# A change to a kernel

A Trainium2 kernel in raw Bass. Each change is traced through the code before it is run; then its result is given, and at the end why.

## The inputs

From the reference program:

~~~python
D_MODEL = 1024
BATCH = 1
SEQ = 256
DEPTH = 2
CTX_LEN = 256
GRID_W = 64
EPS = 1e-6
MLA_HEADS = 4
MLA_Q_RANK = 256
MLA_KV_RANK = 128
MLA_NOPE = 64
MLA_ROPE = 32
MLA_V = 64
ROPE_BASE = 10000.0
Q_BLOCK = 128
NA_HEADS = 4
NA_DIM = 64
NA_KR = 8
NA_KC = 16
ML_HEADS = 4
ML_QK = 64
ML_V = 128
ML_CHUNK = 128
N_EXPERTS = 16
D_EXPERT = 1024
EC_FACTOR = 2
MLA_W = MLA_HEADS * MLA_V
NA_W = NA_HEADS * NA_DIM
ML_W = ML_HEADS * ML_V
IN_SIZES = (MLA_Q_RANK, MLA_KV_RANK, MLA_ROPE,
            NA_W, NA_W, NA_W,
            ML_HEADS * ML_QK, ML_HEADS * ML_QK, ML_W, ML_W, 4 * ML_HEADS,
            3 * D_MODEL)
D_IN = sum(IN_SIZES)
kernel_name = 'hybrid_mla_natten_mlstm_ecmoe_diffusion'
_drawn_inputs = setup_inputs
def setup_inputs(seed: int = 0) -> dict:
    key = jax.random.key(seed)
    ks = iter(jax.random.split(key, 32))
    nrm = lambda shape, scale: jax.random.normal(next(ks), shape, jnp.float32) * scale
    L, D = DEPTH, D_MODEL
    f_bias = jnp.linspace(3.0, 6.0, ML_HEADS)
    gate_base = jnp.concatenate([jnp.zeros(ML_HEADS), f_bias, jnp.zeros(ML_HEADS), f_bias])
    return {
        'x': nrm((BATCH, SEQ, D), 1.0),
        'c': nrm((BATCH, D), 1.0),
        'ctx': nrm((BATCH, CTX_LEN, D), 1.0),
        'c_ctx': nrm((D,), 1.0),
        'w_mod': nrm((L, D, 6 * D), 0.5 * D ** -0.5),
        'b_mod': nrm((L, 6 * D), 0.02),
        'g_pre1': 1.0 + nrm((L, D), 0.02),
        'g_post1': 1.0 + nrm((L, D), 0.02),
        'g_pre2': 1.0 + nrm((L, D), 0.02),
        'g_post2': 1.0 + nrm((L, D), 0.02),
        'w_in': nrm((L, D, D_IN), D ** -0.5),
        'g_q': 1.0 + nrm((L, MLA_Q_RANK), 0.02),
        'g_kv': 1.0 + nrm((L, MLA_KV_RANK), 0.02),
        'w_uq': nrm((L, MLA_Q_RANK, MLA_HEADS, MLA_NOPE + MLA_ROPE), MLA_Q_RANK ** -0.5),
        'w_ukv': nrm((L, MLA_KV_RANK, MLA_HEADS, MLA_NOPE + MLA_V), MLA_KV_RANK ** -0.5),
        'rpb': nrm((L, NA_HEADS, 2 * NA_KR - 1, 2 * NA_KC - 1), 0.1),
        'b_ml_gates': gate_base + nrm((L, 4 * ML_HEADS), 0.1),
        'g_ml': 1.0 + nrm((L, ML_W), 0.02),
        'w_br_mla': nrm((L, MLA_W, D), MLA_W ** -0.5),
        'w_br_na': nrm((L, NA_W, D), NA_W ** -0.5),
        'w_br_ml': nrm((L, ML_W, D), ML_W ** -0.5),
        'w_out': nrm((L, D, D), D ** -0.5),
        'w_router': nrm((L, D, N_EXPERTS), D ** -0.5),
        'w_e1': nrm((L, N_EXPERTS, D, D_EXPERT), D ** -0.5),
        'w_e3': nrm((L, N_EXPERTS, D, D_EXPERT), D ** -0.5),
        'w_e2': nrm((L, N_EXPERTS, D_EXPERT, D), D_EXPERT ** -0.5),
    }
def setup_inputs(seed=0):
    import zlib
    import numpy as np
    out = dict(_drawn_inputs(seed))
    spreads = {}
    factors = {'g_post2': 3.091, 'g_q': 7.716, 'g_kv': 2.715, 'rpb': 5.281}
    for name, (base, spread) in spreads.items():
        noise = np.random.default_rng([zlib.crc32(name.encode()), seed]).standard_normal(out[name].shape)
        drawn = base * np.exp(spread * noise) if base else spread * noise
        out[name] = jnp.asarray(drawn.astype(out[name].dtype))
    for name, factor in factors.items():
        out[name] = (out[name] * factor).astype(out[name].dtype)
    return out
~~~

## The kernel

This version passes the check below. Parts that the changes do not touch are left out, as marked.

~~~python
from contextlib import ExitStack
import numpy as np
import concourse.bass as bass
from concourse import mybir
F32 = mybir.dt.float32
ALU = mybir.AluOpType
ACT = mybir.ActivationFunctionType
AX = mybir.AxisListType
P = 128
D = 1024
KD = D // P
CTX = 256
SEQ = 256
T = CTX + SEQ
EPS = 1e-6
NEG = -1e30
GRID_W = 64
HEADS = 4
Q_RANK = 256
NOPE = 64
ROPE = 32
QK = NOPE + ROPE
NA_KR, NA_KC = 8, 16
RPB_R, RPB_C = 2 * NA_KR - 1, 2 * NA_KC - 1
ML_V = 128
N_EXP = 16
CAP = 32
GROUP = P // CAP
SLOTS = 8
SLOT = 2048
BLK = SLOT // KD
# ... lines 32 to 34 left out
def rope_table():
# ... lines 36 to 38 left out
    inv = (np.float32(10000.0) ** (-np.arange(nf, dtype=np.float32) / np.float32(nf))).astype(np.float32)
    ang = (pos[:, None, :] * inv[None, :, None]).astype(np.float32)
    cos = np.repeat(np.cos(ang)[:, None], 2, 1).reshape(ROPE, SEQ)
    sin = np.stack([-np.sin(ang), np.sin(ang)], 1).reshape(ROPE, SEQ)
    return np.stack([cos, sin], 1).astype(np.float32)
class Layer:
    def __init__(self, n):
# ... lines 46 to 49 left out
        self.tq = slice(self.t0, T)
        self.nt = len(self.chunks)
        self.ns = len(self.streams)
        self.units = [(kind, 2 * hp + i, t) for kind in ("mla", "na") for hp in range(HEADS // 2) for t in self.chunks
                      for i in range(2)]
        self.pairs = [(h, d) for h in range(HEADS) for d in range(2)]
        self.M = CAP * self.ns
        self.NT = P // self.M
        self.NW = D // self.NT
UNITS0, PAIRS0 = 32, 8
LAYER0 = dict(
    params_mg=16, params=64, wgp_ready=1, wuqr_ready=1, v_ones=1, rel_loaded=16 * 2 * HEADS, rel_mm=1, rel_turned=1, rel_ready=1,
# ... lines 62 to 68 stand in the diff
    x_post1=4, x_post2=4, logit_parts=4, lgT_ready=4, logits=4, logits_used=4, lg_shift=1, lg_exp=1, aff_ready=1, affT_tr=1, rank_ready=1, rank_tr=1,
    hot_ready=16, rows_scaled=16, weighted=4, gathered=16, gt_tr=4, gt_ready=4, xs_lat=8, xs_ctx=8, silu=N_EXP,
    hid_ready=N_EXP, hid_tr=N_EXP, hidT_ready=N_EXP, y_taken=N_EXP,
    scattered=32, ya_added=33,
)
def before(name, l):
    return LAYER0[name] * l
# ... lines 76 to 94 left out
            loads += [("mod", *MOD_GROUPS[o], k) for o, k in mods_first(layer, step)]
        if 1 <= jp < KD // 2 - 1:
            loads += [("branch", layer, jp + 1)]
    loads += [("out", layer, nb) for nb in range(D // BLK)]
    return loads
def ring_loads(layer):
# ... lines 101 to 107 stand in the diff
    turn = 0
    for name in 2 * PROJECTIONS:
        if name[:2] in ("nq", "nk", "nv"):
            b = 7
        elif name[:4] == "gate" and name[4] != "_":
            b = 6 + int(name[4]) % 2
# ... lines 114 to 120 left out
def pj_index(l, name):
    return l * len(PROJECTIONS) + PROJECTIONS.index(name)
# ... lines 123 to 166 left out
def backbone(nc, x, c, ctx, c_ctx, w_mod, b_mod, g_pre1, g_post1, g_pre2, g_post2, w_in, g_q, g_kv, w_uq, w_ukv,
             rpb, b_ml_gates, g_ml, w_br_mla, w_br_na, w_br_ml, w_out, w_router, w_e1, w_e3, w_e2, rope, out):
    with ExitStack() as stack:
# ... lines 170 to 172 left out
        def sem(name):
            if name not in sems:
                sems[name] = stack.enter_context(nc.semaphore(name))
            return sems[name]
# ... lines 177 to 192 left out
        wuq = sb("wuq", 2, HEADS, QK + ROPE)
# ... lines 194 to 198 left out
        vcol = sb("vcol", 32)
# ... lines 200 to 208 left out
        arena = sb("arena", ARENA)
        def view(at, *dims):
            n = int(np.prod(dims))
            assert at + n <= ARENA, (at, dims)
            v = arena[:, at:at + n]
            if len(dims) == 1:
                return v
            names = "abcde"[:len(dims)]
            return v.rearrange(f"p ({' '.join(names)}) -> p {' '.join(names)}",
                               **{k: d for k, d in zip(names, dims)})
        hT = view(0, KD, T)
        mT = view(4096, HEADS, T)
# ... lines 221 to 226 left out
        sgo = view(14352, HEADS, T)
        mv1 = view(10240, 4, HEADS, ML_V + 1)
        hml = view(12304, 4, HEADS, ML_V)
# ... lines 230 to 232 left out
        R3 = view(21008, 3, T)
        gcol = view(22544, 4, 64)
        enm = view(22800, 4, 64)
        xn1 = view(12304, 4, D)
        junk1 = view(19968, D)
        cq = view(10240, 2, T)
# ... lines 239 to 260 stand in the diff
        G1 = view(18432, 2, D)
        tmp1 = view(20480, D)
        junk_y = view(12288, D)
        hots, Srs, Sgs = ([view(19968 + 512 * b, 2, 2, P), view(19200 + 256 * b, 1, 2, P)] for b in range(3))
        mod4_acc = [view(at, 512) for at in (13312, 13824, 21504, 22912)]
        XTs = [view(8192, 4, KD, P), view(6144, 4, KD, P)]
        XSTs = [[view(8192 + 2048 * b, KD, GROUP, 64) for b in range(2)],
                [view(8192 + 1024 * b, KD, GROUP, 32) for b in range(2)]]
# ... lines 269 to 276 left out
        affT = view(22144, SEQ)
        lgT = view(22400, T)
        wk = [view(22400 + 256 * b, SEQ) for b in range(2)]
        GT = view(22400, 2, SEQ)
        msk = view(22912, SEQ)
        csum = view(23168, SEQ)
        pmT = view(23424, 2, 32)
        shl = view(23488, 2, N_EXP)
        wuq_flat = wuq.rearrange("p k h e -> p (k h e)")
        wrs = wuq_flat[:, 0:512].rearrange("p (s k e) -> p s k e", s=2, k=KD)
        wsh = wuq_flat[:, 512:768].rearrange("p (s k e) -> p s k e", s=2, k=KD)
        ps = stack.enter_context(nc.psum_tensor("ps", [P, 8, 512], F32))
        COL_C, COL_GQ, COL_GKV, COL_GML = 0, 16, 20, 22
# ... lines 290 to 302 left out
        used = sem("weights_used")
# ... lines 304 to 306 left out
        def _(sp):
            sp.dma_start(vrow[0:8, :], c.rearrange("a (k p) -> (a k) p", p=P)).then_inc(small, 16)
            sp.dma_start(vrow[8:16, :], c_ctx.rearrange("(k p) -> k p", p=P)).then_inc(small, 16)
            sp.dma_start(vrow[16:20, :], g_q.rearrange("l (k p) -> (l k) p", p=P)).then_inc(small, 16)
            sp.dma_start(vrow[20:22, :], g_kv).then_inc(small, 16)
            sp.dma_start(vrow[22:30, :], g_ml.rearrange("l (k p) -> (l k) p", p=P)).then_inc(small, 16)
            sp.dma_start(rope_t[64:96, :, :], rope).then_inc(small, 16)
            for s, src in ((1, x), (0, ctx)):
                sp.dma_start(X[:, 2 * s:2 * s + 2, :], src.rearrange("a (c p) d -> p (a c) d", p=P)).then_inc(sem("x_loaded"), 16)
            def spare_free(l, name):
                if name[:3] == "mix" and name[3:].isdigit():
                    sp.wait_ge(sem("mg_branch"), before("mg_branch", l) + 24)
                    if l == 0:
                        sp.wait_ge(sem("mod_part"), 2 * KD + 4 + int(name[3:]) + 1)
                elif name == "ctx_rows":
                    sp.wait_ge(sem("n1_xn"), before("n1_xn", l) + 4)
                elif name == "mixer_consts":
                    sp.wait_ge(sem("roped"), before("roped", l) + 1)
                    sp.wait_ge(sem("proj_ready"), pj_index(l, "v3") + 1)
                elif name == "old_rows":
# ... lines 327 to 333 stand in the diff
                    sp.wait_ge(sem("x_post1"), before("x_post1", l) + layers[l].nt)
                elif name == "yg":
                    sp.wait_ge(sem("n2_rstd"), before("n2_rstd", l) + layers[l].nt)
                    sp.wait_ge(sem("mod_summed"), 3)
                elif name == "xst1":
                    sp.wait_ge(sem("logit_parts"), before("logit_parts", l) + layers[l].nt)
                else:
                    sp.wait_ge(sem("wo_ready"), before("wo_ready", l) + 4 * layers[l].nt)
            def load(n, dst, src):
                if isinstance(SLOT_OF[n], str):
                    spare_free(0 if n < BASE[1] else 1, SLOT_OF[n])
                elif PREVIOUS[n] is not None:
                    sp.wait_ge(used, PREVIOUS[n] + 1)
                sp.dma_start(dst, src).then_inc(landed(n), 16)
            for l in range(2):
                n_ring, n_expert = BASE[l], BASE[l] + len(ring_loads(l))
                for (kind, lw, *a), j in issue_order(l):
                    if kind == "mod4":
                        sp.wait_ge(sem("mg_branch"), 24)
                        if a[0] >= 4:
                            sp.wait_ge(sem("mod_part"), 2 * KD + a[0] - 3)
                        g = MOD_GROUPS[4][1]
                        sp.dma_start(spare_slots[f"mix{a[0] % 4}"], w_mod[1, a[0] * P:(a[0] + 1) * P, g * SLOT:(g + 1) * SLOT])\
# ... lines 357 to 359 left out
                    if kind == "branch":
                        jp = a[0]
                        if jp < 2:
                            sp.wait_ge(sem("attn_score"), before("attn_score", l) + len(layers[l].units) // 2 + 1)
                        else:
                            sp.wait_ge(sem("mg_branch"), before("mg_branch", l) + 6 * (jp - 1))
                        cols = slice(jp * BLK, (jp + 1) * BLK)
                        for k0, w in ((0, w_br_mla), (2, w_br_na), (4, w_br_ml)):
                            k1 = k0 + w.shape[1] // P
# ... lines 369 to 384 left out
            for s in range(2):
                sp.wait_ge(sem("x_post2"), before("x_post2", 1) + s + 1)
                sp.dma_start(out[0, s * P:(s + 1) * P, :], X[:, 2 + s, :]).then_inc(sem("out_stored"), 16)
            sp.wait_ge(sem("out_stored"), 32)
        @block.gpsimd
        def _(pool):
# ... lines 391 to 400 left out
            def params_mla(l):
                for k in range(2):
                    pool.dma_start(wuq[:, k, :, 0:QK], w_uq[l, k * P:(k + 1) * P, :, :]).then_inc(sem("params"), 16)
# ... lines 404 to 476 left out
            def gates_weights(l):
# ... lines 478 to 481 left out
                for d in range(2):
                    for f in range(2):
                        at = (2 * d + f) * HEADS
                        own(pool.tensor_copy(gate_sum[:, f, d, 0:HEADS], sum4[:, at:at + HEADS]))
                pool.nop().then_inc(sem("wgp_ready"), 1)
            def rope_weights(l):
# ... lines 488 to 492 left out
                pool.nop().then_inc(sem("wuqr_ready"), 1)
# ... lines 494 to 497 left out
            def rel_bias(l):
                pool.wait_ge(sem("sc_ready"), before("sc_ready", l) + HEADS)
                for r in range(2):
                    for h in range(HEADS):
                        at = ((l * HEADS + h) * RPB_R + NA_KR - 1 - 2 - r) * RPB_C + NA_KC - GRID_W
                        src = bass.AP(rpb.tensor, at, [[1, GRID_W], [RPB_C, 6], [1, GRID_W]])
                        pool.dma_start(BT[64 * r:64 * r + 64, h, :, :], src).then_inc(sem("rel_loaded"), 16)
                pool.wait_ge(sem("rel_turned"), before("rel_turned", l) + 1)
                half = NA_KC // 2
# ... lines 507 to 515 left out
            for l in range(2):
                for f in range(2):
                    for d in range(2):
                        p0 = 64 * f + 32 * d
                        at = (2 * d + f) * HEADS
# ... lines 521 to 531 left out
            def router_weights(l):
                pool.wait_ge(sem("router_loaded"), 64 * (l + 1))
                pool.wait_ge(sem("mod_col"), 6 if l else 3)
                pool.wait_ge(sem("proj_ready"), pj_index(l, "q3") + 1)
# ... lines 536 to 543 left out
            for l, L in enumerate(layers):
# ... lines 545 to 552 left out
                for g in range(GROUPS):
# ... lines 554 to 563 left out
                    if g == 0:
                        pool.wait_ge(used, expert_load(l, 1, 1, 3) + 1 if l == 0 else expert_load(l, 0, 2, 3) + 1)
# ... lines 566 to 572 left out
        def _(pe):
            taken = [0]
            def next_slot():
                n = taken[0]
                taken[0] += 1
                pe.wait_ge(landed(n), 16 * USE[n])
                return w_slot(n)
            def transpose(o, i, n):
                return pe.transpose(o, i, ident[0:n, 0:n])
            def mod_product(o, k):
# ... lines 583 to 586 left out
                mm.then_inc(used, 1)
# ... lines 588 to 591 left out
                    pe.wait_ge(sem("mod_part"), KD * (o - 2) + k + 1)
# ... lines 593 to 604 left out
                        pe.wait_ge(sem("mod_part"), KD * (o - 1))
# ... lines 606 to 647 left out
            slot_done = [False]
            def project(l, name, o, pairs, release=False):
                i = pj_index(l, name)
                assert i == pj[0]
                pj[0] += 1
                if BANK_USED_BY[i] is not None:
                    pe.wait_ge(sem("proj_taken"), BANK_USED_BY[i] + 1)
                for k, (a, b) in enumerate(pairs):
                    mm = pe.matmul(o(ps[:, PROJECTION_BANK[i], :]), a, b, start=k == 0, stop=k == len(pairs) - 1)
                    if k == 0 and slot_done[0]:
                        mm.then_inc(used, 1)
                        slot_done[0] = False
                mm.then_inc(sem("proj_ready"), 1)
                slot_done[0] |= release
            def blk(w, n=BLK):
                return w[:, 0:KD * n].rearrange("p (k n) -> p k n", k=KD)
            def feature_major(l, name, w, j, tok, release):
                project(l, name, lambda b: b[:, tok],
                        [(w[:, k, j * P:(j + 1) * P], hT[:, k, tok]) for k in range(KD)], release)
# ... lines 667 to 669 left out
            for l, L in enumerate(layers):
                tq = L.tq
# ... lines 672 to 689 left out
                def parts_of(name, stationary, ready):
# ... lines 691 to 693 left out
                    if BANK_USED_BY[i] is not None:
                        pe.wait_ge(sem("proj_taken"), BANK_USED_BY[i] + 1)
# ... lines 696 to 706 left out
                pe.wait_ge(sem("proj_taken"), pj_index(l, "gate_parts") + 1)
# ... lines 708 to 724 left out
                pe.wait_ge(sem("proj_taken"), pj[0])
# ... lines 726 to 774 left out
                feature_major(l, "ckv", w, 0, slice(0, T), False)
                parts_of("kr_parts", lambda k: w[:, k, P:P + ROPE], False)
                slot_done[0] = True
                w_cq = blk(next_slot())
                for j in range(2):
                    feature_major(l, f"cq{j}", w_cq, j, tq, j == 1)
                i = pj_index(l, "kr")
                assert i == pj[0]
                pj[0] += 1
                pe.wait_ge(sem("proj_taken"), pj_index(l, "kr_parts") + 1)
                pe.wait_ge(sem("proj_taken"), BANK_USED_BY[i] + 1)
                pe.matmul(ps[64:96, PROJECTION_BANK[i], :], sum4[:, :], kr_parts, start=True, stop=True).then_inc(used, 1)
                slot_done[0] = False
                pe.matmul(ps[96:128, PROJECTION_BANK[i], 0:SEQ], sum4_turned[:, :], kr_parts[:, CTX:T], start=True, stop=True)\
                    .then_inc(sem("proj_ready"), 1)
                pe.wait_ge(sem("proj_taken"), pj_index(l, "ckv") + 1)
                project(l, "ckv_sum", lambda b: b[:, :], [(ones[:, :], sq[:, 2, :])])
                pe.wait_ge(sem("proj_taken"), pj_index(l, "cq1") + 1)
                project(l, "cq_sum", lambda b: b[:, tq], [(ones[:, :], sq[:, k, tq]) for k in range(2)])
                pe.wait_ge(sem("rel_loaded"), before("rel_loaded", l) + 2 * HEADS * 16)
                pe.wait_ge(sem("num_used"), before("num_used", l) + len(L.pairs) * L.nt // 2)
                bt = BT.rearrange("p h d c -> p (h d c)")
# ... lines 797 to 829 stand in the diff
                def score(i):
                    kind, h, t = L.units[i]
                    nkey = T if t >= 2 else CTX
                    if i >= 2:
                        pe.wait_ge(sem("attn_exp"), before("attn_exp", l) + i - 1)
                    p0 = 64 * (h % 2)
                    if kind == "mla":
                        a, b = qT[0:QK, h, t * P:(t + 1) * P], kT[0:QK, h, 0:nkey]
# ... lines 838 to 840 left out
                def turn(i):
# ... lines 842 to 846 left out
                    for j in range(nk_):
                        mm = transpose(ps[:, 2 + i % 2, j * P:(j + 1) * P], Pa[i % 2][:, j * P:(j + 1) * P], P)
                    mm.then_inc(sem("attn_tr"), 1)
                def values(i):
                    kind, h, t = L.units[i]
                    nk_ = 4 if t >= 2 else 2
                    v = vM if kind == "mla" else nv
# ... lines 854 to 856 left out
                    for j in range(nk_):
                        for b in range(2):
                            mm = pe.matmul(ps[64 * b:64 * b + 64, 4 + i // 2 % 2, 0:P], v[:, j, (h + b) * 64:(h + b + 1) * 64],
                                           PT[b][:, j * P:(j + 1) * P], start=j == 0, stop=j == nk_ - 1)
                    mm.then_inc(sem("attn_v"), 1)
                def gate_products(n0, n1):
                    for n in range(n0, n1):
                        f, k = divmod(n, KD)
                        g = pj_index(l, f"gate{f}")
                        if n % (2 * KD) == 0:
                            gate_w[0] = blk(next_slot())
                        if k == 0:
                            assert g == pj[0]
                            pj[0] += 1
                            if BANK_USED_BY[g] is not None:
                                pe.wait_ge(sem("proj_taken"), BANK_USED_BY[g] + 1)
                        mm = pe.matmul(ps[:, PROJECTION_BANK[g], tq], gate_w[0][:, k, (f % 2) * P:(f % 2 + 1) * P], hT[:, k, tq],
# ... lines 874 to 882 stand in the diff
                    if i < nu:
                        score(i)
                    if i < nu:
                        gate_products(6 * KD * i // nu, 6 * KD * (i + 1) // nu)
                    if 1 <= i <= nu:
# ... lines 888 to 891 left out
                pe.wait_ge(sem("proj_taken"), pj[0])
                pe.nop().then_inc(used, 1)
                u = 0
                for jp in range(KD // 2):
                    wb = branches[jp % 2]
                    pe.wait_ge(sem(f"branch_landed_{jp % 2}"), 48 * (2 * l + jp // 2 + 1))
                    for m in range(3):
                        if jp:
                            wg = blk(next_slot())
                        for half in range(2):
                            if u >= 3:
                                pe.wait_ge(sem("mg_used"), before("mg_used", l) + u - 2)
                            cols = slice(half * P, (half + 1) * P)
# ... lines 905 to 909 left out
                            k0, src = ((0, aT["mla"]), (2, aT["na"]), (4, mT))[m]
                            nk_ = 4 if m == 2 else 2
                            freed = 0
                            for k in range(nk_):
# ... lines 914 to 917 left out
                                if freed and k == nk_ - 2:
                                    mm.then_inc(used, freed)
                            mm.then_inc(sem("mg_branch"), 1)
# ... lines 921 to 933 left out
                pe.wait_ge(sem("merged"), before("merged", l) + KD)
                wo = [blk(next_slot()) for nb in range(D // BLK)]
                o = 0
                for t in L.chunks:
                    for nb in range(D // BLK):
                        if o >= 6:
                            pe.wait_ge(sem("wo_taken"), before("wo_taken", l) + o - 5)
                        for k in range(KD):
                            mm = pe.matmul(ps[:, o % 6, 0:BLK], merged[:, k, t * P:(t + 1) * P], wo[nb][:, k, :],
                                           start=k == 0, stop=k == KD - 1)
                            if k == 0 and t == L.chunks[-1] and nb:
                                mm.then_inc(used, 1)
# ... lines 946 to 953 left out
                pe.nop().then_inc(used, 1)
# ... lines 955 to 981 left out
                def logit_sums(j):
                    t = L.chunks[j]
                    at = (t % 2 * L.ns + L.streams.index(t // 2)) * N_EXP
# ... lines 985 to 997 left out
                    pe.wait_ge(sem("mod_part"), 3 * KD)
# ... lines 999 to 1041 left out
                def scatter(g):
# ... lines 1043 to 1045 left out
                    for o in range(NB_):
                        si, c2, half = o // 4, (o // 2) % 2, o % 2
# ... lines 1048 to 1051 left out
                def expert_in(e, m):
                    for q in range(4):
# ... lines 1054 to 1069 left out
                        mm.then_inc(used, 1)
# ... lines 1071 to 1075 left out
                def expert_out(e):
# ... lines 1077 to 1079 left out
                    for q in range(4):
# ... lines 1081 to 1087 left out
                        mm.then_inc(used, 1)
                gather(0)
                for e in range(N_EXP + 1):
# ... lines 1091 to 1094 left out
                    g, at = divmod(e, GROUP)
# ... lines 1096 to 1116 left out
        def _(act):
# ... lines 1118 to 1127 left out
            def exp_ln():
                act.preload_act_table_set("natural_log_exp_and_others")
# ... lines 1130 to 1137 left out
            def norm_ctx(l, which, dst):
                n = f"n{which}"
                sc, sh = ((SC1, SH1), (SC2, SH2))[which - 1]
                for k in range(KD):
                    act.wait_ge(sem(f"{n}_tr"), before(f"{n}_tr", l) + k + 1)
                    act.activation(dst[:, k, 0:CTX], ps[:, k % 2, 0:CTX], ACT.Identity, bias=mod_col(l, sh, k, 0),
                                   scale=mod_col(l, sc, k, 0)).then_inc(sem(f"{n}_ctx"), 1)
            pj = [0]
            def bank(l, name):
                i = pj_index(l, name)
                assert i == pj[0]
                pj[0] += 1
                act.wait_ge(sem("proj_ready"), i + 1)
                return ps[:, PROJECTION_BANK[i], :]
            def took(ins):
                ins.then_inc(sem("proj_taken"), 1)
            def took_plain(o, i, func=ACT.Copy, scale=1.0):
                took(act.activation(o, i, func, scale=scale))
# ... lines 1156 to 1164 left out
            for l, L in enumerate(layers):
                tq, nt = L.tq, L.nt
# ... lines 1167 to 1172 left out
                if l == 0:
                    for k in range(KD):
                        act.wait_ge(sem("n1_tr"), k + 1)
                        copy(hT[:, k, 0:CTX], ps[:, k % 2, 0:CTX]).then_inc(sem("raw_ctx"), 1)
# ... lines 1177 to 1225 left out
                for t in L.chunks:
                    for h in range(HEADS):
# ... lines 1228 to 1232 left out
                b = bank(l, "ckv")
                copy(ckv, b)
                took(act.activation(sq[:, 2, :], b, ACT.Square))
                took_plain(kr_parts, bank(l, "kr_parts"))
                for c2 in range(2):
                    b = bank(l, f"cq{c2}")
                    copy(cq[:, c2, tq], b[:, tq])
                    took(act.activation(sq[:, c2, tq], b[:, tq], ACT.Square))
                b = bank(l, "kr")
                copy(kT[64:96, :, 0:CTX], b[64:96, 0:CTX].rearrange("p (a t) -> p a t", a=1).to_broadcast([32, HEADS, CTX]))
                copy(kr_a, b[64:96, CTX:T])
                took(copy(kr_b, b[96:128, 0:SEQ]))
                for j, (name, n_) in ((1, ("ckv_sum", P)), (0, ("cq_sum", Q_RANK))):
                    b = bank(l, name)
# ... lines 1247 to 1267 stand in the diff
                    if i >= 2:
                        act.wait_ge(sem("attn_v"), before("attn_v", l) + i // 2)
                    copy(PT[i % 2][:, 0:n_], ps[:, 2 + i % 2, 0:n_]).then_inc(sem("attn_pt"), 1)
                nu = len(L.units)
                for i in range(nu + 1):
                    if i < nu:
                        n_ = T if L.units[i][2] >= 2 else CTX
# ... lines 1275 to 1277 left out
                        act.activation(Pa[i % 2][:, 0:n_], ps[:, i % 2, 0:n_], ACT.Exp, bias=stat[:, 32 + i % 2:33 + i % 2],
# ... lines 1279 to 1281 left out
                    for f in range(6):
                        if i < nu and gate_step(f, nu) == i:
                            took_plain(early[f][:, tq], bank(l, f"gate{f}")[:, tq])
                act.wait_ge(sem("attn_o"), before("attn_o", l) + nu // 2)
                act.wait_ge(sem("proj_taken"), pj[0])
                for u in range(24):
# ... lines 1288 to 1292 left out
                    act.activation(sg_m[u % 3][:, tq], src[:, tq], ACT.Sigmoid).then_inc(sem("mg_sig"), 1)
# ... lines 1294 to 1296 left out
                def gate_rows_taken(which, G):
                    for si, s in enumerate(L.streams):
                        for half in range(2):
                            act.wait_ge(sem(f"g{which}_ready"), before(f"g{which}_ready", l) + 2 * si + half + 1)
                            copy(G[:, s, 512 * half:512 * half + 512], ps[:, gate_bank(which, 2 * si + half), :]).then_inc(sem(f"g{which}_taken"), 1)
# ... lines 1302 to 1370 left out
                for e in range(N_EXP + 1):
                    if e < N_EXP:
                        act.wait_ge(used, expert_load(l, e, 0, 3) + 1)
# ... lines 1374 to 1379 left out
                    g, at = divmod(e, GROUP)
# ... lines 1381 to 1397 left out
        def _(dve):
# ... lines 1399 to 1403 left out
            def mod_row(o):
# ... lines 1405 to 1408 left out
                else:
                    dve.wait_ge(used, mod_loaded(o))
                dve.wait_ge(sem("mod_rows_ready"), o + 1)
                own(dve.tensor_tensor(dst, ps[:, 6, :], b_row[:, :], ALU.add))
                dve.scalar_tensor_tensor(out=dst, in0=dst, scalar=one_add[:, g:g + 1], in1=g_row[:, :],
                                         op0=ALU.add, op1=ALU.mult).then_inc(sem("mod_row"), 1)
# ... lines 1415 to 1419 left out
                    dve.wait_ge(sem("mod_part"), done_)
# ... lines 1421 to 1428 left out
                ins.then_inc(sem("mod_part"), 1)
# ... lines 1430 to 1433 left out
                dve.wait_ge(sem("mod_part"), 2 * KD + k)
# ... lines 1435 to 1441 left out
                ins.then_inc(sem("mod_part"), 1)
            def norm_rows(l, which, j, t, dst):
# ... lines 1444 to 1448 left out
                dve.tensor_scalar(a, b, stat[:, t:t + 1], None, ALU.mult).then_inc(sem(f"{n}_xn"), 1)
            def norm_lat(l, which, hdst):
                n = f"n{which}"
                sc, sh = ((SC1, SH1), (SC2, SH2))[which - 1]
                for k in range(KD):
                    dve.wait_ge(sem(f"{n}_tr"), before(f"{n}_tr", l) + k + 1)
                    dve.tensor_scalar(hdst[:, k, CTX:T], ps[:, 2 + k % 2, 0:SEQ], mod_col(l, sc, k, 1), mod_col(l, sh, k, 1),
                                      ALU.mult, ALU.add).then_inc(sem(f"{n}_lat"), 1)
            dve.wait_ge(sem("consts_ready"), 1)
            for l, L in enumerate(layers):
                tq, nt = L.tq, L.nt
                for t in range(4):
                    norm_rows(l, 1, t, t, xn1)
                if l == 0:
                    for k in range(KD):
                        dve.wait_ge(sem("n1_tr"), k + 1)
                        dve.tensor_copy(hT[:, k, CTX:T], ps[:, 2 + k % 2, 0:SEQ]).then_inc(sem("raw_lat"), 1)
# ... lines 1466 to 1475 left out
                dve.wait_ge(sem("proj_taken"), pj_index(l, "gate_rows") + 1)
                fg = slice(64, 128)
                dve.scalar_tensor_tensor(out=rA[fg, :], in0=rF[fg, :], scalar=-1.0, in1=rF[fg, :],
                                         op0=ALU.mult, op1=ALU.max).then_inc(sem("abs_f"), 1)
# ... lines 1480 to 1559 left out
                dve.tensor_tensor(hv, hv, rb, ALU.mult).then_inc(sem("hn_ready"), 1)
                dve.wait_ge(small, 16 * 6)
                cos, sin = rope_t[64:96, 0, :], rope_t[64:96, 1, :]
                dve.wait_ge(sem("proj_taken"), pj_index(l, "kr") + 1)
                own(dve.tensor_tensor(kr_a, kr_a, cos, ALU.mult))
                own(dve.tensor_tensor(kr_b, kr_b, sin, ALU.mult))
                def heads(a):
                    return a.rearrange("p (a t) -> p a t", a=1).to_broadcast([32, HEADS, SEQ])
                dve.tensor_tensor(kT[64:96, :, CTX:T], heads(kr_a), heads(kr_b), ALU.add)
                dve.wait_ge(sem("proj_taken"), pj_index(l, "cq_sum") + 1)
                for c2 in range(2):
                    at = COL_GQ + 2 * l + c2
                    dve.scalar_tensor_tensor(out=cq[:, c2, tq], in0=cq[:, c2, tq], scalar=vcol[:, at:at + 1],
                                             in1=rs2[0][:, tq], op0=ALU.mult, op1=ALU.mult)
                dve.scalar_tensor_tensor(out=ckv, in0=ckv, scalar=vcol[:, COL_GKV + l:COL_GKV + l + 1],
                                         in1=rs2[1], op0=ALU.mult, op1=ALU.mult).then_inc(sem("lowrank_ready"), 1)
# ... lines 1576 to 1593 stand in the diff
                    dve.wait_ge(sem("attn_score"), before("attn_score", l) + i + 1)
                    if kind == "na" and t >= 2:
                        d0 = 2 - 2 * (t - 2)
                        loc = ps[:, i % 2, CTX:T]
                        dve.wait_ge(sem("rel_ready"), before("rel_ready", l) + 1)
                        own(dve.tensor_tensor(loc, loc, BT[:, h, d0:d0 + 4, :].rearrange("p d c -> p (d c)"), ALU.add))
                    dve.tensor_reduce(stat[:, 32 + i % 2:33 + i % 2], ps[:, i % 2, 0:n_], AX.X, ALU.max, negate=True)\
                        .then_inc(sem("attn_max"), 1)
                def normalise(i):
                    n_ = T if L.units[i][2] >= 2 else CTX
                    dve.wait_ge(sem("attn_exp"), before("attn_exp", l) + i + 1)
                    own(dve.reciprocal(stat[:, 36 + i % 2:37 + i % 2], stat[:, 34 + i % 2:35 + i % 2]))
                    dve.tensor_scalar(Pa[i % 2][:, 0:n_], Pa[i % 2][:, 0:n_], stat[:, 36 + i % 2:37 + i % 2], None, ALU.mult)\
# ... lines 1607 to 1620 left out
                for u in range(24):
                    jp, m, half = u // 6, (u // 2) % 3, u % 2
                    dst = merged[:, 2 * jp + half, tq]
                    dve.wait_ge(sem("mg_sig"), before("mg_sig", l) + u + 1)
                    dve.wait_ge(sem("mg_branch"), before("mg_branch", l) + u + 1)
                    if m == 0:
                        dve.tensor_tensor(dst, sg_m[u % 3][:, tq], ps[:, 3 + u % 3, tq], ALU.mult).then_inc(sem("mg_used"), 1)
                    else:
# ... lines 1629 to 1632 left out
                        if m == 2:
                            ins.then_inc(sem("merged"), 1)
                            dve.wait_ge(sem("merged"), before("merged", l) + 2 * jp + half + 1)
# ... lines 1636 to 1659 left out
                def logits_of(j):
# ... lines 1661 to 1665 left out
                    dve.scalar_tensor_tensor(out=lg[:, a, :], in0=ps[:, 3 + 4 * (j % 2), a * N_EXP:(a + 1) * N_EXP],
                                             scalar=stat[:, t:t + 1], in1=shl[:, si, :],
                                             op0=ALU.mult, op1=ALU.add).then_inc(sem("logits_used"), 1)
# ... lines 1669 to 1693 left out
                dve.tensor_tensor(af, lgs, per_token(60), ALU.mult).then_inc(sem("aff_ready"), 1)
# ... lines 1695 to 1709 left out
                def one_hot(g):
# ... lines 1711 to 1713 left out
                    for si in range(ns):
                        for c2 in range(2):
                            at = si * N_EXP + GROUP * g
# ... lines 1717 to 1733 left out
                def scatter_add(g):
                    for o in range(NB_):
                        si, c2, half = o // 4, (o // 2) % 2, o % 2
# ... lines 1737 to 1740 left out
                for e in range(N_EXP + 1):
                    g, at = divmod(e, GROUP)
# ... lines 1743 to 1748 left out
                    if e < N_EXP:
                        dve.wait_ge(sem("silu"), before("silu", l) + e + 1)
                        dve.wait_ge(used, expert_load(l, e, 1, 3) + 1)
                        dve.tensor_tensor(hids[l][:, 0:NW], sghs[l][:, 0:NW], ps[:, 1, 0:NW], ALU.mult)\
                            .then_inc(sem("hid_ready"), 1)
                    if e:
                        ee = (e - 1) % GROUP
                        dve.wait_ge(used, expert_load(l, e - 1, 2, 3) + 1)
                        for j in range(4):
                            si, at = y_piece(L, j)
# ... lines 1759 to 1811 left out
~~~

## The check

Each version is built for the chip and then run in the instruction-level simulator with its race detector on. The run must end, and the outputs must be finite and agree with the reference within bounds. A version can fail by a data race, a semaphore race, a deadlock, NaN or inf, wrong values, a read of memory that it has not written, or a refusal by the build. The simulator fills memory that was never written with NaN and refuses most reads of bytes that still belong to an earlier tile.

## Change 1, to the kernel above

~~~diff
--- before.py
+++ after.py
@@ -62,7 +62,7 @@
     n1_rstd=4, n1_xn=4, n1_tr=KD, n1_lat=KD, n1_ctx=KD, n2_rstd=4, router_scaled=1, shift_ready=1, xt_lo=4, xt_hi=4, xt_act=4, xt_dve=4,
     abs_f=1, log1p=1, rows_ready=1, rows_tr=1, cols_ready=1, sc_ready=HEADS, nm_ready=PAIRS0, e1_ready=4 * PAIRS0,
     exp_done=4 * PAIRS0, p_ready=PAIRS0, num_ready=2 * PAIRS0, num_used=2 * PAIRS0, head_rstd=1, hn_ready=1,
-    hm_tr=HEADS, mlstm_out=HEADS, lowrank_ready=1, roped=1,
+    hm_tr=HEADS, mlstm_out=HEADS, hm_taken=HEADS, lowrank_ready=1, roped=1,
     attn_score=UNITS0, attn_max=UNITS0, attn_exp=UNITS0, attn_p=UNITS0, attn_tr=UNITS0, attn_pt=UNITS0,
     attn_v=UNITS0 // 2, attn_o=UNITS0 // 2, mg_gate=18, mg_sig=24, mg_branch=24, mg_used=24, merged=KD,
     wo_ready=16, wo_taken=16, g1_ready=4, g1_taken=4, g2_ready=4, g2_taken=4, post1_rstd=4, post2_rstd=4,
@@ -101,7 +101,7 @@
     return [w for w in weight_loads(layer) if w[0] != "branch"]
 PROJECTIONS = ["gate_parts", "mq0", "gate_rows", "mq1", "mk0", "mk1", *(f"mv{h}{t}" for h in range(2) for t in range(4)),
       "nq0", "nq1", "nk0", "nk1", *(f"nv{t}" for t in range(4)), "ckv", "kr_parts", "cq0", "cq1", "kr", "ckv_sum", "cq_sum",
-      *(f"mo{h}" for h in range(HEADS)), "k0", "k1", *(f"v{t}" for t in range(4)), *(f"q{h}" for h in range(HEADS)),
+      "mo0", "mo1", *(f"q{h}" for h in range(HEADS)), "k0", "k1", *(f"v{t}" for t in range(4)), "mo2", "mo3",
       *(f"gate{f}" for f in range(6))]
 PROJECTION_BANK, BANK_USED_BY = [], []
 def _assign_banks():
@@ -239,22 +239,22 @@
         ckv = view(11264, T)
         sq = view(21520, 3, T)
         rs2 = [view(11776, T), view(23056, T)]
-        qT = view(14352, HEADS, T)
+        qT = view(12304, HEADS, T)
         kT = view(16400, HEADS, T)
-        vM = view(21520, 4, HEADS * 64)
+        vM = view(22544, 4, HEADS * 64)
         krt = view(9728, 2, SEQ)
         kr_a, kr_b = (krt[64:96, b, :] for b in range(2))
-        qrt = view(12800, HEADS, SEQ)
+        qrt = view(21520, HEADS, SEQ)
         nq = view(18448, 2, T)
         nk = view(19472, 2, T)
         nv = view(20496, 4, HEADS * 64)
-        early = [view(at, T) for at in (10240, 10752, 11264, 13824, 22544, 23056)]
+        early = [view(at, T) for at in (10240, 10752, 11264, 11776, 21520, 22032)]
         BT = view(8192, HEADS, 6, GRID_W)
-        Pa = [view(11776 + 512 * b, T) for b in range(2)]
-        PT = [view(12800 + 512 * b, T) for b in range(2)]
-        branches = [view(14336 + SLOT * b, SLOT).rearrange("p (k n) -> p k n", k=KD) for b in range(2)]
+        Pa = [view(14352 + 512 * b, T) for b in range(2)]
+        PT = [view(15376 + 512 * b, T) for b in range(2)]
+        branches = [view(12304 + 4096 * b, SLOT).rearrange("p (k n) -> p k n", k=KD) for b in range(2)]
         merged = view(8192, KD, T)
-        sg_m = [view(12288 + 512 * b, T) for b in range(3)]
+        sg_m = [view(14352 + 512 * b, T) for b in range(3)]
         tmp_m = view(20480, T)
         mod_acc = [view(20992, SLOT), view(18432, SLOT)]
         Ym = view(14336, 4, D)
@@ -327,7 +327,7 @@
                     sp.wait_ge(sem("mod_tr"), 6)
                 elif name == "ya0":
                     if l:
-                        sp.wait_ge(sem("mg_branch"), before("mg_branch", l) + 18)
+                        sp.wait_ge(sem("merged"), before("merged", l) + KD)
                     else:
                         sp.wait_ge(sem("x_post1"), 2)
                 elif name in ("ya1", "gains"):
@@ -797,33 +797,32 @@
                 for b in range(3):
                     mm = pe.matmul(ps[:, 4 + b, :], flip[:, :], bt[:, 512 * b:512 * b + 512], start=True, stop=True)
                 mm.then_inc(sem("rel_mm"), 1)
-                for half in range(2):
-                    w = blk(next_slot())
-                    for j in range(2):
-                        feature_major(l, f"mo{2 * half + j}", w, j, tq, j == 1)
+                pe.wait_ge(sem("hn_ready"), before("hn_ready", l) + 1)
+                pe.wait_ge(sem("rel_turned"), before("rel_turned", l) + 1)
                 def turn_heads(hs):
                     for h in hs:
                         if h >= 2:
-                            pe.wait_ge(sem("mlstm_out"), before("mlstm_out", l) + h - 1)
+                            pe.wait_ge(sem("hm_taken"), before("hm_taken", l) + h - 1)
                         for t in L.chunks:
                             mm = transpose(ps[:, 4 + h % 2, t * P:(t + 1) * P], hml[:, t, h, :], P)
-                            if slot_done[0]:
-                                mm.then_inc(used, 1)
-                                slot_done[0] = False
                         mm.then_inc(sem("hm_tr"), 1)
-                pe.wait_ge(sem("hn_ready"), before("hn_ready", l) + 1)
-                pe.wait_ge(sem("rel_turned"), before("rel_turned", l) + 1)
                 turn_heads((0, 1))
+                w = blk(next_slot())
+                for j in range(2):
+                    feature_major(l, f"mo{j}", w, j, tq, j == 1)
+                    if j == 0:
+                        turn_heads((2, 3))
                 pe.wait_ge(sem("lowrank_ready"), before("lowrank_ready", l) + 1)
+                pe.wait_ge(sem("wuqr_ready"), before("wuqr_ready", l) + 1)
+                for h in range(HEADS):
+                    project(l, f"q{h}", lambda b: b[:, tq], [(wuq[:, k, h, :], cq[:, k, tq]) for k in range(2)])
                 for hp in range(HEADS // 2):
                     project(l, f"k{hp}", lambda b: b[:, :], [(wukv[:, 0, hp * P:(hp + 1) * P], ckv[:, :])])
                 for t in range(4):
                     project(l, f"v{t}", lambda b: b[:, 0:256], [(ckv[:, t * P:(t + 1) * P], wukv[:, 1, :])])
-                turn_heads((2, 3))
-                pe.wait_ge(sem("wuqr_ready"), before("wuqr_ready", l) + 1)
-                for h in range(HEADS):
-                    project(l, f"q{h}", lambda b: b[:, tq], [(wuq[:, k, h, :], cq[:, k, tq]) for k in range(2)])
-                pe.wait_ge(sem("mlstm_out"), before("mlstm_out", l) + HEADS)
+                w = blk(next_slot())
+                for j in range(2):
+                    feature_major(l, f"mo{2 + j}", w, j, tq, j == 1)
                 pe.wait_ge(sem("proj_taken"), pj[0])
                 pe.wait_ge(sem("roped"), before("roped", l) + 1)
                 pe.wait_ge(sem("rel_turned"), before("rel_turned", l) + 1)
@@ -874,9 +873,10 @@
                                        start=k == 0, stop=k == KD - 1, skip_group_check=True)
                         if k == KD - 1:
                             mm.then_inc(sem("proj_ready"), 1)
-                        if n and n % (2 * KD) == 0:
+                        if n % (2 * KD) == 0:
                             mm.then_inc(used, 1)
                 gate_w = [None]
+                slot_done[0] = False
                 nu = len(L.units)
                 pe.wait_ge(sem("rel_turned"), before("rel_turned", l) + 1)
                 for i in range(nu + 2):
@@ -1247,21 +1247,24 @@
                     cols = tq if j == 0 else slice(0, T)
                     own(act.activation(rs2[j][:, cols], b[:, cols], ACT.Ln, bias=eps_t[:, 0:1], scale=1.0 / n_))
                     took(act.activation(rs2[j][:, cols], rs2[j][:, cols], ACT.Exp, scale=-0.5))
+                for h in range(2):
+                    took_plain(sgo[:, h, tq], bank(l, f"mo{h}")[:, tq], ACT.Sigmoid)
+                scale = float(np.float32(QK) ** np.float32(-0.5))
+                act.wait_ge(sem("hm_tr"), before("hm_tr", l) + HEADS)
                 for h in range(HEADS):
-                    took_plain(sgo[:, h, tq], bank(l, f"mo{h}")[:, tq], ACT.Sigmoid)
-                exp_ln()
+                    b = bank(l, f"q{h}")
+                    act.activation(qT[0:QK, h, tq], b[0:QK, tq], ACT.Copy, scale=scale)
+                    took_plain(qrt[64:96, h, :], b[QK:P, CTX:T], scale=scale)
                 for hp in range(HEADS // 2):
                     b = bank(l, f"k{hp}")
                     copy(kT[0:64, 2 * hp, :], b[0:64, :])
                     took_plain(kT[0:64, 2 * hp + 1, :], b[64:128, :])
                 for t in range(4):
                     took_plain(vM[:, t, :], bank(l, f"v{t}")[:, 0:256])
-                scale = float(np.float32(QK) ** np.float32(-0.5))
+                for h in range(2, HEADS):
+                    took_plain(sgo[:, h, tq], bank(l, f"mo{h}")[:, tq], ACT.Sigmoid)
+                exp_ln()
                 act.wait_ge(sem("mlstm_out"), before("mlstm_out", l) + HEADS)
-                for h in range(HEADS):
-                    b = bank(l, f"q{h}")
-                    act.activation(qT[0:QK, h, tq], b[0:QK, tq], ACT.Copy, scale=scale)
-                    took_plain(qrt[64:96, h, :], b[QK:P, CTX:T], scale=scale)
                 def pt_copy(i):
                     n_ = T if L.units[i][2] >= 2 else CTX
                     act.wait_ge(sem("attn_tr"), before("attn_tr", l) + i + 1)
@@ -1576,18 +1579,20 @@
                 dve.wait_ge(sem("rel_mm"), before("rel_mm", l) + 1)
                 dve.tensor_copy(BT.rearrange("p h d c -> p (h d c)").rearrange("p (b n) -> p b n", b=3), ps[:, 4:7, :])\
                     .then_inc(sem("rel_turned"), 1)
-                dve.wait_ge(sem("proj_taken"), pj_index(l, "mo3") + 1)
                 for h in range(HEADS):
                     dve.wait_ge(sem("hm_tr"), before("hm_tr", l) + h + 1)
                     at = COL_GML + 4 * l + h
-                    dve.scalar_tensor_tensor(out=mT[:, h, tq], in0=ps[:, 4 + h % 2, tq], scalar=vcol[:, at:at + 1],
-                                             in1=sgo[:, h, tq], op0=ALU.mult, op1=ALU.mult)\
-                        .then_inc(sem("mlstm_out"), 1)
+                    dve.tensor_scalar(mT[:, h, tq], ps[:, 4 + h % 2, tq], vcol[:, at:at + 1], None, ALU.mult)\
+                        .then_inc(sem("hm_taken"), 1)
                 dve.wait_ge(sem("proj_taken"), pj_index(l, "q3") + 1)
                 ql = qT[64:96, :, CTX:T]
                 own(dve.tensor_tensor(ql, ql, heads(cos), ALU.mult))
                 own(dve.tensor_tensor(qrt[64:96, :, :], qrt[64:96, :, :], heads(sin), ALU.mult))
                 dve.tensor_tensor(ql, ql, qrt[64:96, :, :], ALU.add).then_inc(sem("roped"), 1)
+                dve.wait_ge(sem("hm_taken"), before("hm_taken", l) + HEADS)
+                for h in range(HEADS):
+                    dve.wait_ge(sem("proj_taken"), pj_index(l, f"mo{h}") + 1)
+                    dve.tensor_tensor(mT[:, h, tq], mT[:, h, tq], sgo[:, h, tq], ALU.mult).then_inc(sem("mlstm_out"), 1)
                 def row_max(i):
                     kind, h, t = L.units[i]
                     n_ = T if t >= 2 else CTX
~~~

### Trace

1. The hunks in order.
 - `LAYER0` gains `hm_taken=HEADS`.
 - `PROJECTIONS` becomes mo0, mo1, q0..q3, k0, k1, v0..v3, mo2, mo3, then the gates.
 - Views: qT 12304..14352, vM 22544..23568, qrt 21520..22544, early at 10240, 10752, 11264, 11776, 21520 and 22032. Pa is 14352..15376, PT 15376..16400, branches 12304..14352 and 16400..18448, sg_m 14352..15888.
 - Sync: `ya0` in layer 1 waits `merged` + KD.
 - PE: transposes move ahead of mo0 and inside the first mo pair. The q, k, v and mo2/3 blocks are reordered, and a `mlstm_out` wait goes.
 - PE: gate products signal `used` at n=0 too, and `slot_done` is reset.
 - ACT: blocks reordered, with a `hm_tr` wait before q.
 - DVE: the head scaling is split into `tensor_scalar` with `hm_taken`, and a later multiply by `sgo` with `mlstm_out`.

2. Projection order. PE issues ckv_sum, cq_sum, mo0, mo1, q0..3, k0, k1, v0..3, mo2, mo3. ACT calls `bank` in that same sequence, and both sides assert `i == pj[0]`. The gates follow on both. The indices agree.

3. The `used` counter. After kr, `slot_done` is False. mo1 has release, so q0's first matmul signals. mo3 has release, but no `project` follows it. Is that slot's signal lost or doubled? `gate_products` at n=0 satisfies `n % 16 == 0` and signals once, and `slot_done[0] = False` drops the flag. n=16 and n=32 release the first two gate slots, and the nop after the attention releases the third. The old code released the two mo slots at mo2 and at the first head transpose. The total is the same, and each signal follows the last matmul on its slot in PE order. The Trainium skill's tensor engine page has matmuls start and complete in program order.

4. Can PE, DVE and ACT wait in a ring? PE needs `hn_ready` and `rel_turned`, then transposes heads 0 and 1 (`hm_tr` 1, 2). DVE has passed `lowrank_ready` and done `rel_turned`, and takes them (`hm_taken` 1, 2). PE issues mo0; head 2 needs `hm_taken` >= 1 and head 3 needs >= 2. Then `hm_tr` reaches 4 and mo1 issues. ACT takes mo0 and mo1 with no wait of its own on DVE, then waits `hm_tr` 4, which PE reaches before mo1. DVE waits for q3 taken, then ropes, then waits for mo0..mo3 taken. ACT takes mo2 and mo3 before its `mlstm_out` wait. PE waits for all taken and for `roped`, both reachable. The queue does not close into a ring. In layer 1 `before` adds 4 to `hm_taken`, and four increments occur per layer.

5. Banks 4 and 5. Heads 0 and 2 share bank 4. Head 2's transpose waits `hm_taken` >= 1, after DVE's read. `values` later writes 4 and 5; is this still fenced without the PE wait on `mlstm_out`? PE waits `roped`, which DVE signals after its fourth `hm_taken` read in its strict FIFO. The two q rope multiplies also go through `own`. The relative bias matmul used banks 4 to 6, and `rel_turned` precedes the transposes. The mo and q bank numbers sit in left-out lines, but old mo ran with no wait on `rel_turned` and old q followed head transposes in 4 and 5. `BANK_USED_BY` is recomputed from the list.

6. qT over hml, both 12304..14352. ACT's first qT write comes after `hm_tr` + 4, so every transpose has read `hml`. DVE's rope on qT waits q3 taken, so it reads written bytes.

7. qrt 21520..22544 lies on sq[0:2] and R3. The cq_sum matmuls read sq before q is issued, and ACT observed their `proj_ready`. vM 22544..23568 lies on sq[2], gcol, enm and rs2[1]. rs2[1] is last read by the ckv multiply that signals `lowrank_ready`, and PE waits on that before q, k and v. ACT writes vM only after v's `proj_ready`. gcol and enm belong to the mLSTM, before `hn_ready` on DVE. The end 23568 equals the end of rs2[1], so it is within ARENA.

8. mT as a two-pass product. `tensor_scalar` from PSUM with a [P,1] scalar is legal: one PSUM tensor input, fp32 out to SBUF. The Trainium skill's vector engine page warns that a same-engine read after write needs a semaphore. `dve.wait_ge(sem("hm_taken"), ... + HEADS)` supplies it. sgo is guarded by `proj_taken` for each mo. The product keeps its value.

9. Pa and PT at 14352..16400 lie on sgo. ACT waits `mlstm_out` + 4 before the first Exp, so DVE's reads of sgo are over. PE's merge reads of mT need `mlstm_out` as well; DVE issued those multiplies before `row_max`, and ACT's wait precedes `attn_exp`, which PE waits on. This closes transitively.

10. Branch slots lie on qT and kT. The load for jp 0 and 1 waits `attn_score` + nu//2 + 1. `units` lists all mla units first, so with nu=32 count 17 means all 16 mla scores and one na score are done. na scores read nq and nk from 18448, past 18448's boundary exactly. Closed by that wait; jp 2 and 3 wait `mg_branch` 6 and 12.

11. sg_m on Pa and PT: ACT waits `attn_o` for all pairs before the first Sigmoid. Ym (14336..) covers sg_m; PE waits `merged` + KD before the output product. `mod4_acc` 13312 and 13824 now lie in branch 0, and the mod4 load waits `mg_branch` 24, after its last read.

12. early on merged: early[0..3] fill 10240..12288, merged[4..7]. DVE writes merged[4] at u=12, after `mg_sig` >= 13, so sigmoids 0..5 have read them. As written by ACT during attention, early[0..3] overlay cq, ckv and rs2[0], all finished. early[4..5] overlay qrt, fenced by `roped` on PE.

13. early[5] moves from 23056 to 22032, inside mod_acc[0] at 20992..23040. Might a modulation partial write it before sigmoid 5 reads? Old early[4] at 22544 already overlapped that accumulator, so some order existed up to sigmoid 4 at least. The lines placing the partials are left out; the printed ones show no write at u<=5.

14. `ya0` waits `merged` + 8, later than the old `mg_branch` + 18. That protects sg_m if the slot is near 14336. Could it hold up a load that `merged` needs? The issue order is left out; `weight_loads` puts the out weights last and experts are numbered after the ring, so nothing printed shows such a load.

15. The riskiest new access is ACT's qT write over hml, closed by `act.wait_ge(sem("hm_tr"), ... + HEADS)`. What stays open is early[5] beside the accumulator and the later `ya0` wait, neither shown to fail. The forecast is a pass, with a data race as the leading alternative.

Verdict before the run: it passes the check (chance of passing: 77 in 100).

### Result

The version failed with a data race.

~~~text
RaceCondition: Single-core race (core 0)
READ(arena) without proper synchronization with prior op WRITE(arena) that updates branch_landed_1 to 96, but this READ only waited on branch_landed_1 >= 48. The prior op is SDMA packets on HWDGE queue of SP (qSPDynamicHW) engines 0,1,2,3,4,5,6,7,8,9,10,11,12,13,14,15 (#65 on engine 0).
Prior Instruction I-159 :  SP DMACopy out=[dt.float32@arena_set+17424:[[23568, 128], [256, 4], [1, 256]]] in=[dt.float32@in_w_br_ml_dram_set+768:[[1024, 128], [131072, 4], [1, 256]]] queue=qSPDynamicHW mode=Copy oob_is_err=True cce_op=AluOpType.bypass single_packet=False ant_dge_precooked=True  update:S[branch_landed_1]+=16
Current Instruction I-9706 : DVE TensorScalarPtr out=[dt.float32@arena_set+18432:[[23568, 128], [1, 2048]]] in=[dt.float32@ring_set+14336:[[16384, 128], [1, 2048]], dt.float32@cT_set+161:[[256, 128], [1, 1]], dt.float32@arena_set+18432:[[23568, 128], [1, 2048]]] op0=AluOpType.mult reverse0=False op1=AluOpType.add reverse1=False apply_transpose=False is_tensor_scalar_addr=False is_scalar_tensor_tensor=True is_tensor_tensor_scan=False negate_second_output=False  update:S[mod_part]++1
~~~

## Trying a fix

The message sets a DVE read of 2048 words at arena+18432, which is `mod_acc[1]`, against an SP load of `w_br_ml` at arena+17424, four blocks of 256, ending at 18448. That load is the tail of `branches[1]`: 12304 + 4096 = 16400, so it ends 16 words inside the accumulator. The second load raises `branch_landed_1` to 96, while the DVE has observed only 48. Before the change this slot ended at 18432. The changed `branches` line set it off; step 10 saw the end at 18448 but compared it only with `nq`. A wait would leave shared words to be overwritten, so with `mod_acc[1]` left where it is the slot must end by 18432. `PT` ends at 16400, hence `qT`, `Pa`, `PT`, `branches` and `sg_m` must all move down by 16.

~~~diff
--- before.py
+++ after.py
@@ -240,5 +240,5 @@
         sq = view(21520, 3, T)
         rs2 = [view(11776, T), view(23056, T)]
-        qT = view(12304, HEADS, T)
+        qT = view(12288, HEADS, T)
         kT = view(16400, HEADS, T)
         vM = view(22544, 4, HEADS * 64)
@@ -251,9 +251,9 @@
         early = [view(at, T) for at in (10240, 10752, 11264, 11776, 21520, 22032)]
         BT = view(8192, HEADS, 6, GRID_W)
-        Pa = [view(14352 + 512 * b, T) for b in range(2)]
-        PT = [view(15376 + 512 * b, T) for b in range(2)]
-        branches = [view(12304 + 4096 * b, SLOT).rearrange("p (k n) -> p k n", k=KD) for b in range(2)]
+        Pa = [view(14336 + 512 * b, T) for b in range(2)]
+        PT = [view(15360 + 512 * b, T) for b in range(2)]
+        branches = [view(12288 + 4096 * b, SLOT).rearrange("p (k n) -> p k n", k=KD) for b in range(2)]
         merged = view(8192, KD, T)
-        sg_m = [view(14352 + 512 * b, T) for b in range(3)]
+        sg_m = [view(14336 + 512 * b, T) for b in range(3)]
         tmp_m = view(20480, T)
         mod_acc = [view(20992, SLOT), view(18432, SLOT)]
~~~

`branches` now fill 12288..14336 and 16384..18432, with `Pa` and `PT` exactly between them, so `mod_acc[1]` shares no word with a branch slot. The 16 new words of `qT` lie past `early`, `merged` and `rs2[0]`, on the tail of `mv1`, whose PE products precede the head transposes that ACT awaits through `hm_tr`. `early[5]` inside `mod_acc[0]` and left-out readers remain the main risks; a pass is more likely than not. Chance of passing: 79 in 100.

The patched version passed the check.

The run confirms that the 16-column overlap was the fault: with `branches[1]` ending at 18432 the check passes; no run on a chip is shown. The patch cures it by disjoint storage, adds no wait and gives up nothing of the change. "Must all move" is too strong: `sg_m` at 14352..15888 already fitted between the new branch buffers. The order claimed for the tail of `mv1` rests partly on left-out lines.

## Why change 1 failed

The rule comes from the view arithmetic: where two views are live together, the parts in use at the same time need disjoint columns on the partitions they share, and two that share columns at different times need an order between their uses. Before the change, `view(14336 + SLOT * b, SLOT)` ended `branches[1]` exactly where `mod_acc[1]` begins, so no wait was needed. A chip could be harmed too: the load can replace 16 columns of a live sum, or DVE can replace 16 weight columns before PE uses them. The wrong values themselves were not run.

The trace in hindsight. Step 10 went wrong. It took the new end of the branch buffer and compared it only with the attention operands: "na scores read nq and nk from 18448, past 18448's boundary exactly. Closed by that wait". The wait on `attn_score` for `jp` 0 and 1, and the `mg_branch` wait for the reported `jp` = 3 load, order the loads against attention and the merge, not against the modulation accumulator. Step 13 looked at the accumulators but named only `mod_acc[0]` at 20992..23040, for `early[5]`. No step compared `mod_acc[1]`.

The context line `mod_acc = [view(20992, SLOT), view(18432, SLOT)]` stands two lines under the changed views. The printed end of the weight list adds `("mod", ...)` loads in the same loop over `jp` as `("branch", layer, jp + 1)`, which points to modulation work running alongside the merge.

Step 13's own concern stays in the patched version: its `early[5]` at 22032 still lies inside `mod_acc[0]`, and the check accepted it. Step 15 listed that and `ya0` as the open points and missed the real one.

To carry over. When a hand-placed view in a shared arena moves, compare its new start and end with every view live in the same phase, including unchanged neighbours that used to abut it. A shift of 16 columns is enough to give bytes two owners.
